# A change to a kernel

A Trainium2 kernel in raw Bass. Each change is traced through the code before it is run; then its result is given, and at the end why.

## The inputs

From the reference program:

~~~python
D_MODEL = 1024
BATCH = 1
SEQ = 512
DEPTH = 1
D_MIX = D_MODEL
D_LRU = D_MIX // 2
LRU_HEADS = 8
LRU_HEAD_DIM = D_LRU // LRU_HEADS
CONV_WIDTH = 4
LRU_C = 8.0
D_FOURIER = D_MIX - D_LRU
FOURIER_GROUPS = 4
FOURIER_GROUP_DIM = D_FOURIER // FOURIER_GROUPS
D_IN_PROJ = 2 * D_LRU + D_FOURIER
N_EXPERTS = 16
CAPACITY_FACTOR = 2
D_FF_EXPERT = 2 * D_MODEL
EPS = 1e-6
CHUNK = 64
LEFT_CHUNKS = 8
BAND_CHUNKS = LEFT_CHUNKS + 1
BAND = BAND_CHUNKS * CHUNK
N_HEADS = 8
HEAD_DIM = 64
ATTN_WIDTH = N_HEADS * HEAD_DIM
MAX_REL = 128
N_REL = CHUNK + MAX_REL
ATTN_SCALE = 1.0 / math.sqrt(HEAD_DIM)
NEG_INF = -1e30
SSM_WIDTH = 512
SSM_GROUP = 16
SSM_GROUPS = SSM_WIDTH // SSM_GROUP
SSM_STATE = 64
DT_MIN = 0.001
DT_MAX = 0.1
NORM_EPS = 1e-6
IN_COLS = 4 * ATTN_WIDTH + 2 * SSM_WIDTH + 2 * D_MODEL
SPLITS = list(np.cumsum([ATTN_WIDTH, ATTN_WIDTH, ATTN_WIDTH, ATTN_WIDTH, SSM_WIDTH, SSM_WIDTH, D_MODEL])[:])
_drawn_inputs = setup_inputs
def setup_inputs(seed=0):
    out = dict(first_inputs(seed))
    for name, value in second_inputs(seed + 1).items():
        if name != "x":
            out[name + "_2"] = value
    return out
def setup_inputs(seed=0):
    import zlib
    import numpy as np
    out = dict(_drawn_inputs(seed))
    spreads = {}
    factors = {'norm1_g': 3.136,
     'conv_b': 2.914,
     'lru_ba_f': 8.0,
     'lru_bx_f': 8.0,
     'lru_ba_b': 8.0,
     'lru_bx_b': 8.0,
     'norm2_g': 3.665,
     'normf_g': 2.712,
     'norm_gain_2': 8.0,
     'rel_bias_2': 8.0,
     'ssm_a_re_2': 64.0,
     'ssm_a_im_2': 64.0,
     'ssm_log_dt_2': 64.0,
     'ssm_b_re_2': 64.0,
     'ssm_b_im_2': 64.0,
     'ssm_c_re_2': 64.0,
     'ssm_c_im_2': 64.0,
     'b_glu_2': 53.947,
     'gate_bias_2': 40.359,
     'final_gain_2': 7.792}
    for name, (base, spread) in spreads.items():
        noise = np.random.default_rng([zlib.crc32(name.encode()), seed]).standard_normal(out[name].shape)
        drawn = base * np.exp(spread * noise) if base else spread * noise
        out[name] = __import__('jax').numpy.asarray(drawn.astype(out[name].dtype))
    for name, factor in factors.items():
        out[name] = (out[name] * factor).astype(out[name].dtype)
    return out
~~~

## The kernel

This version passes the check below. Parts that the changes do not touch are left out, as marked.

~~~python
from contextlib import ExitStack
import numpy as np
import concourse.bass as bass
from concourse import mybir
f32, f32r = mybir.dt.float32, mybir.dt.float32r
ALU = mybir.AluOpType
ACT = mybir.ActivationFunctionType
AX = mybir.AxisListType.X
P = 128
S = 512
D = 1024
TT = S // P
KT = D // P
LRU = D // 2
CT = LRU // P
CONV = 4
CONV_LEFT = CONV // 2
NE = 16
CAP = 2 * S // NE
FF = 2 * D
EPS = 1e-6
GELU_C = 0.7978845608028654
# ... lines 23 to 28 stand in the diff
GRP, SG, NS = 32, 16, 64
T8 = P // SG
NCH = S // T8
GP = GRP // 2
CGP = GP // CT
# ... lines 34 to 39 left out
SBUF = 53200
UNIT = 2048
RING = 12
RING2 = 3
# ... lines 44 to 46 left out
WIDE_RING = RING // 2
EARLY = 3
MOE_RING = WIDE_RING + EARLY
# ... lines 50 to 55 stand in the diff
        ("a_re", GP), ("a_im", GP), ("log_dt", GP), ("skip", CT), ("rb_far", HEADS),
        ("w_router", KT * 2 * NE), ("g2w", KT)]
# ... lines 58 to 66 left out
class Jobs:
    def __init__(self, bank_full, unit_used):
        self.bank_full, self.unit_used = bank_full, unit_used
        self.uses, self.told, self.of, self.turn = [0] * 8, [0] * 8, {}, 0
    def add(self, name, bank=None, unit=None):
        if bank is None:
            bank = self.turn
            self.turn = (self.turn + 1) % 8
        if unit is None:
            self.told[bank] += 1
            end = (self.bank_full[bank], self.told[bank])
        else:
            end = (self.unit_used, unit + 1)
        self.of[name] = (bank, self.uses[bank], end)
        self.uses[bank] += 1
    def bank(self, name):
        return self.of[name][0]
    def before(self, name):
        return self.of[name][1]
    def end(self, name):
        return self.of[name][2]
def build(nc, x, cols_d, cst_d, wbd_d, w_in, dft_s, w_out, w_gate, w_up, w_down, gf_d, w_in2, relp,
          bc_d, w_glu, w_ao, w_so, w_out2, gfin_d, out, u_dram, y_dram, x_dram, l_dram):
    with ExitStack() as ctx:
        base = (nc.sbuf_base + 31) // 32 * 32
        ends = {}
        def area(name, off, *shape, parts=P, dtype=f32):
            n = int(np.prod(shape))
            assert off >= 0 and off + n <= SBUF, (name, off + n)
            ends[name] = off + -(-n // 8) * 8
            v = nc.alloc_sbuf_tensor_at(name, [P, n], dtype, offset=base + 4 * off)[0:parts, :]
            if len(shape) == 1:
                return v
            letters = "abcd"[:len(shape)]
            return v.rearrange(f"p ({' '.join(letters)}) -> p {' '.join(letters)}",
                               **dict(zip(letters[1:], shape[1:])))
        def area_r(name, off, *shape):
            return area(name, off, *shape, dtype=f32r)
        def flat(v):
            return v.rearrange("p a b -> p (a b)")
# ... lines 107 to 116 left out
        stat = area("stat", ends["cst"], 64)
# ... lines 118 to 121 left out
        ident, dft, slotrow = cst[:, 0:P], cst[:, P:3 * P], cst[:, 3 * P:3 * P + CAP]
        group_of = cst[:, 3 * P + CAP:NCST]
        def col(name, i=0, n=1):
            return cols[:, COL[name] + i:COL[name] + i + n]
# ... lines 126 to 150 left out
        score = area("score", ends["xg"], S, parts=NE)
# ... lines 152 to 160 left out
        qT = area("qT", 0 * UNIT, CT, S)
        kT = area("kT", 1 * UNIT, CT, S)
        v_s = area("v_s", 2 * UNIT, TT, LRU)
        zaT = area("zaT", 3 * UNIT, CT, S)
        zsT = area("zsT", 11 * UNIT, CT, S)
# ... lines 166 to 173 stand in the diff
        rotc = area("rotc", ends["pT"], GP, NCH)
        rots = area("rots", ends["rotc"], GP, NCH)
# ... lines 176 to 183 left out
        lagsb = area("lagsb", ends["uT"], T8 - 1 + T8, SG)
        diag = area("diag", ends["lagsb"], SG)
# ... lines 186 to 190 left out
        st = area("st", ends["wc"], 2, CGP, P)
# ... lines 192 to 201 left out
        za_lo, y_lo, ys_lo, ga_lo = (area_r(f"{n}_lo", ends[n] - w * S, w, S)
                                     for n, w in (("zaT", CT), ("qT", CT), ("kT", CT), ("gaT", KT)))
# ... lines 204 to 209 stand in the diff
        ring_full = [sem(f"ring_full{s}") for s in range(RING)]
        moe_full = [sem(f"moe_full{s}") for s in range(MOE_RING)]
# ... lines 212 to 233 left out
        l_out, toep_in = sem("l_out"), sem("toep_in")
# ... lines 235 to 240 left out
        max_ready, exp_ready, prob_ready = sem("max_ready"), sem("exp_ready"), sem("prob_ready")
# ... lines 242 to 245 left out
        jobs = Jobs(bank_full, unit_used)
# ... lines 247 to 252 left out
        jobs.turn = 0
# ... lines 254 to 288 left out
        M = MOE_END
        jobs.turn = 0
        for n in range(12):
            jobs.add(f"proj{n}", unit=M + n // 2 if n % 2 else None)
        for u in range(2):
            for t in range(TT):
# ... lines 295 to 322 stand in the diff
                jobs.add(f"{what}{n}", unit=M + 20 + u if n == n0 + 3 else None)
        for o in range(8):
            jobs.add(f"fin{o}", unit=M + 29 if o == 7 else None)
        def full(eng, name):
            eng.wait_ge(*jobs.end(name))
        def was_read(eng, name):
            eng.wait_ge(bank_read[jobs.bank(name)], jobs.before(name) + 1)
# ... lines 330 to 336 stand in the diff
        def loaded(eng, unit):
            s = slot_of(unit)
# ... lines 339 to 345 stand in the diff
        split_units = [*in_units, *range(7, B1_UNITS), *range(M, M + 30)]
        split_tiles = [f"{n}{k}" for n, w in (("xT", KT), ("four", 2), ("mix", CT), ("lru", CT), ("yT", KT), ("za", CT), ("y", CT),
                                              ("ys", CT), ("ga", KT)) for k in range(w)]
        split_tiles = [h for t in split_tiles for h in ([t + "_0", t + "_1"] if t[:4] == "four" else [t])]
# ... lines 350 to 365 left out
            return v[:, 0:NDFT] if unit == 7 else v
        def view_r(v, inner):
# ... lines 368 to 373 stand in the diff
            def load(unit, src, inner):
# ... lines 375 to 382 stand in the diff
            for t in range(TT):
                sp.dma_start(xres[:, t, :], x[t * P:(t + 1) * P, :]).then_inc(x_in[t], 16)
# ... lines 385 to 389 left out
            sp.dma_start(ring[7][:, 0:NDFT], dft_s).then_inc(ring_full[7], 16)
            w_out_m = w_out.rearrange("(m p) n -> p m n", p=P)
            for u, m in enumerate((4, 6, 0, 2)):
                if u >= 2:
                    sp.wait_ge(unit_used, in_units[2 + u] + 1)
                load(8 + u, w_out_m[:, m:m + 2, :], D)
            sp.wait_ge(unit_used, 8)
            def load_expert(e, m, dst, arrived):
                if m < KT:
                    w, j = (w_gate, w_up)[m % 2], m // 2
                    src = w[bass.ds(e, 1), 2 * j * P:(2 * j + 2) * P, :].rearrange("a (p i) n -> p (a i n)", i=2)
                else:
                    j = m - KT
                    src = w_down[bass.ds(e, 1), 4 * j * P:(4 * j + 4) * P, :].rearrange("a (p i) n -> p (a i n)", i=4)
                sp.dma_start(dst, src).then_inc(arrived, 16)
            for n in range(E_UNITS):
                if n < WIDE_RING:
                    s = FIRST[n]
                    sp.wait_ge(unit_used, (7, 7, 9, 7, 9, B1_UNITS - 1)[s] + 1)
                elif n == WIDE_RING:
                    sp.wait_ge(unit_used, B1_UNITS)
                elif n == WIDE_RING + 1:
                    sp.wait_ge(*jobs.end("logitT"))
                elif n >= MOE_RING:
                    sp.wait_ge(unit_used, B1_UNITS + n - MOE_RING + 1)
                load_expert(0, n, moe_ring[n % MOE_RING], moe_full[n % MOE_RING])
            with sp.Fori(0, NE // TURN) as i:
                for r in range(TURN):
                    for m in range(E_UNITS):
                        n = (r + 1) * E_UNITS + m
                        sp.wait_ge(unit_used, i * (TURN * E_UNITS) + (B1_UNITS + n - MOE_RING + 1))
# ... lines 421 to 423 left out
            for u, c in enumerate(order):
                load(MOE_END + u, w2[:, :, 256 * c:256 * c + 256], 256)
                if u == RING2 - 1:
                    for t in range(TT):
# ... lines 428 to 434 stand in the diff
                load(MOE_END + 20 + u, k_w[:, :, c:c + 512], 512)
            for i in range(4):
                load(MOE_END + 26 + i, w_out2.rearrange("(m p) n -> p m n", p=P)[:, 2 * i:2 * i + 2, :], D)
            for o in range(2 * TT):
                t, h = o // 2, slice(o % 2 * 512, o % 2 * 512 + 512)
                sp.wait_ge(final_ready, o + 1)
                sp.dma_start(out[t * P:(t + 1) * P, h], xres[:, t, h]).then_inc(stored, 16)
            sp.wait_ge(stored, 16 * 2 * TT)
        @block.tensor
        def _(pe):
            def start(name, **kw):
                b = jobs.bank(name)
                if jobs.before(name):
                    pe.wait_ge(bank_read[b], jobs.before(name))
                return bank[b]
            def finish(name, ins):
                who, _ = jobs.end(name)
                ins.then_inc(who, 1)
# ... lines 453 to 699 left out
            for u in range(2):
                split(M + 6 + u)
                w = both(M + 6 + u, 256)
                for t in range(TT):
# ... lines 704 to 707 left out
                    finish(f"v{u}_{t}", last)
            for n in range(4, 12):
                was_read(pe, f"proj{n}")
# ... lines 711 to 744 stand in the diff
                    b = start(f"{name}_{c}")
                    for g in range(CGP):
                        last = pe.transpose(b[:, g * P:(g + 1) * P], wext[:, i, g, 0:P], ident)
                    finish(f"{name}_{c}", last)
            def ssm_lags(c):
                pe.wait_ge(bbd_ready, 1)
                pe.wait_ge(wc_ready, c + 1)
                b = start(f"lags_{c}")
                for ri in range(2):
                    for g in range(CGP):
                        last = pe.matmul(b[32 * g:32 * g + 32, 0:P], bbd[:, ri, c * CGP + g, :], wc[:, ri, g, 0:P],
                                         start=(ri == 0), stop=(ri == 1))
                finish(f"lags_{c}", last)
            def ssm_states(c):
                pe.wait_ge(u_in, 16 * T8)
                was_read(pe, f"st_re_{c}")
                was_read(pe, f"st_im_{c}")
                b = start(f"state{c}")
                for ri in range(2):
                    for g in range(CG):
                        r = 64 * (g % 2)
                        at = ri * 256 + (g // 2) * NCH
                        last = pe.matmul(b[r:r + 64, at:at + NCH], st[:, ri, g // 2, r:r + 64], ubuf[:, c, g, :],
                                         start=True, stop=True)
                finish(f"state{c}", last)
            def ssm_out(c):
                pe.wait_ge(states_ready, c + 1)
                pe.wait_ge(toep_in, 16 * T8 * (c + 1))
                b = start(f"ssm{c}")
                for g in range(CGP):
                    far = [(wc[:, ri, g, SG:SG + P], hbd[:, ri, g, :, :].rearrange("p a b -> p (a b)"))
                           for ri in range(2)]
                    pe.matmul(b[:, g * P:(g + 1) * P], *far[0], start=True, stop=False)
                    for n in (2 * g, 2 * g + 1):
                        pe.matmul(b[:, n * NCH:(n + 1) * NCH], toep[:, n, :], ubuf[:, c, n, :],
# ... lines 780 to 805 stand in the diff
                split(M + 20 + u)
# ... lines 807 to 810 left out
        def _(act_e):
            steps = [0]
            def link(ins):
                steps[0] += 1
                ins.then_inc(act_step, 1)
                act_e.wait_ge(act_step, steps[0])
            act_e.dma_start(cst, cst_d).then_inc(cst_in, 16)
            act_e.dma_start(cols, cols_d).then_inc(cols_in, 16)
            def squares(n0, first=None):
                for t in range(TT):
                    if first is not None:
                        first(t)
                    act_e.activation(nrm[:, t, :], xres[:, t, :], ACT.Square,
                                     accum_out=stat[:, n0 + t:n0 + t + 1]).then_inc(square_sum, 1)
# ... lines 825 to 828 left out
            def copy_out(name, dst, src=None):
                full(act_e, name)
                read(name, act_e.activation(dst, bank[jobs.bank(name)][:, :] if src is None else src, ACT.Copy))
            def weights_hi(unit):
# ... lines 833 to 839 left out
                elif unit in (M, M + 1):
                    s = B2_HI[unit - M]
                    act_e.wait_ge(unit_used, last_of[s // 2] + 1)
# ... lines 843 to 845 left out
            def tile_hi(dst, src, **kw):
                act_e.activation(dst, src, ACT.Copy, **kw).then_inc(hi_ready, 1)
# ... lines 848 to 955 left out
            with act_e.Fori(0, NE) as e:
# ... lines 957 to 968 left out
                act_e.activation(flat(gselT), bank[1][:, :], ACT.Copy).then_inc(bank_read[1], 1)
# ... lines 970 to 974 left out
            for t in range(TT):
# ... lines 976 to 978 left out
                act_e.activation(spare[2 * (t % 2)], xres[:, t, :], ACT.Square, scale=D ** -0.5,
                                 accum_out=stat[:, 24 + t:25 + t]).then_inc(x_sums, 1)
# ... lines 981 to 983 left out
                act_e.activation(spare[2 * (t % 2) + 1], nrm[:, t, :], ACT.Square, scale=D ** -0.5,
                                 accum_out=stat[:, 32 + t:33 + t]).then_inc(gained_sums, 1)
            scaled_hi("yT", "gb2")
            act_e.wait_ge(prep_in, 1)
            act_e.activation(prep[:, 0, :], col("log_dt", 0, GP), ACT.Exp).then_inc(prep_exp, 1)
            act_e.wait_ge(prep_in, 2)
            act_e.activation(prep[:, 3, :], prep[:, 1, :], ACT.Exp).then_inc(prep_exp, 1)
            act_e.activation(prep[:, 4, :], prep[:, 1, :], ACT.Exp, scale=float(T8)).then_inc(prep_exp, 1)
# ... lines 992 to 999 left out
            for n in range(12):
# ... lines 1001 to 1004 left out
                else:
                    copy_out(f"proj{n}", (qT if n < 8 else kT)[:, n % 4, :])
            for u in range(2):
                weights_hi(M + u + 7)
# ... lines 1009 to 1022 stand in the diff
                    src = bank[jobs.bank(name)][:, :]
                    if g < 2 * CT:
                        dst = (zaT if g < CT else zsT)[:, g % CT, :]
                        act_e.activation(dst, src, ACT.Tanh, scale=0.5).then_inc(th_ready, 1)
                    else:
                        j = g - 2 * CT
                        dst = (gaT if j < KT else gsT)[:, j % KT, :]
# ... lines 1030 to 1044 stand in the diff
                    copy_out(f"ssm{c}", flat(ybuf))
# ... lines 1046 to 1052 stand in the diff
                    for c in cs:
                        act_e.wait_ge(ygelu_in, c + 1)
# ... lines 1055 to 1058 left out
            weights_hi(M + 21)
            weights_hi(M + 22)
# ... lines 1061 to 1067 stand in the diff
            weights_hi(M + 23)
            for c in range(CT):
# ... lines 1070 to 1078 left out
            for o in range(2 * TT):
                was_read(act_e, f"fin{o}")
                h = slice(o % 2 * 512, o % 2 * 512 + 512)
                act_e.activation(nrm[:, o // 2, h], xres[:, o // 2, h], ACT.Square, scale=D ** -0.5,
                                 accum_out=stat[:, 40 + o:41 + o]).then_inc(square_sum, 1)
        @block.gpsimd
        def _(pool):
            steps = [0]
            def link(ins):
                steps[0] += 1
                ins.then_inc(pool_step, 1)
                pool.wait_ge(pool_step, steps[0])
            def roots(n0, count0):
                for t in range(TT):
# ... lines 1093 to 1095 left out
                    pool.tensor_tensor(stat[:, n0 + 4 + t:n0 + 5 + t], c, stat[:, 62:63], ALU.pow).then_inc(root_mean, 1)
# ... lines 1097 to 1109 left out
            for t in range(TT):
# ... lines 1111 to 1116 left out
                pool.tensor_tensor(g, g, stat[:, 62:63], ALU.pow).then_inc(root_mean, 1)
            for t in range(TT):
                c = stat[:, 28 + t:29 + t]
                pool.tensor_tensor(c, c, stat[:, 62:63], ALU.pow).then_inc(x_root, 1)
# ... lines 1121 to 1131 left out
            for t in range(T8):
                pool.dma_start(ubuf[(T8 - 1 - t) * SG:(T8 - t) * SG, :, :, :].rearrange("h c g j -> h (c g) j"),
# ... lines 1134 to 1140 stand in the diff
                cs = slice(c * CGP, (c + 1) * CGP)
                def steps_of(pw):
                    return pw[:, cs, ts].unsqueeze(3).to_broadcast([P, CGP, ts.stop - ts.start, SG])
# ... lines 1144 to 1160 left out
            for c in range(CT):
                was_read(pool, f"lags_{c}")
                pool.dma_start(l_dram[c], lagsb.rearrange("p d c -> p (d c)")).then_inc(l_out, 16)
                pool.wait_ge(l_out, 16 * (c + 1))
                row = (2 * T8 - 1) * SG
                for t in range(T8):
                    pool.dma_start(toep[t * SG:(t + 1) * SG, :, :],
                                   bass.AP(tensor=l_dram.tensor, offset=c * P * row + t * SG,
                                           ap=[[row, SG], [SG * row, CG], [1, P]])).then_inc(toep_in, 16)
# ... lines 1170 to 1172 left out
                was_read(pool, f"ssm{c}")
                for t in range(T8):
# ... lines 1175 to 1183 stand in the diff
                pool.wait_ge(square_sum, 2 * TT + 2 * t + 1)
                link(pool.tensor_scalar(c, stat[:, 40 + 2 * t:41 + 2 * t], 1.0, EPS, ALU.mult, ALU.add))
                pool.wait_ge(square_sum, 2 * TT + 2 * t + 2)
                link(pool.tensor_tensor(c, c, stat[:, 41 + 2 * t:42 + 2 * t], ALU.add))
                pool.tensor_tensor(stat[:, 52 + t:53 + t], c, stat[:, 62:63], ALU.pow).then_inc(root_mean, 1)
        @block.vector
        def _(dve):
            steps = [0]
            def link(ins):
                steps[0] += 1
                ins.then_inc(dve_step, 1)
                dve.wait_ge(dve_step, steps[0])
            def tt(out_, a, b, op):
                return dve.tensor_tensor(out_, a, b, op)
            def stt(out_, a, s, b, op0, op1):
                return dve.scalar_tensor_tensor(out_, a, s, b, op0, op1)
# ... lines 1200 to 1208 left out
            def tile_lo(tile, dst, src, hi):
                high_stands(dve, tile)
                tt(dst, src, hi, ALU.subtract).then_inc(lo_ready, 1)
# ... lines 1212 to 1220 left out
            tt(kneg, kneg, col("lam", 0, 2 * CT), ALU.max).then_inc(halves, 1)
# ... lines 1222 to 1515 left out
            def input_table(c):
                cs = slice(c * CGP, (c + 1) * CGP)
                def steps_of(pw):
                    return pw[:, cs, 0:T8].unsqueeze(3).to_broadcast([P, CGP, T8, SG])
                def chans_of(v):
                    return v[:, cs, :].unsqueeze(2).to_broadcast([P, CGP, T8, SG])
                wr, wi = (wext[:, i, :, :].rearrange("p g (t c) -> p g t c", t=T8) for i in range(2))
                s = tmp[:, 1, :].rearrange("p (g t c) -> p g t c", g=CGP, t=T8)
                tt(wr, steps_of(pw_re), chans_of(bc[:, 0, :, :]), ALU.mult)
                link(tt(s, steps_of(pw_im), chans_of(bc[:, 1, :, :]), ALU.mult))
                link(tt(wr, wr, s, ALU.subtract))
                tt(wi, steps_of(pw_re), chans_of(bc[:, 1, :, :]), ALU.mult)
                link(tt(s, steps_of(pw_im), chans_of(bc[:, 0, :, :]), ALU.mult))
                tt(wi, wi, s, ALU.add).then_inc(wext_ready, 1)
            def states(c):
                cs = slice(c * CGP, (c + 1) * CGP)
                name = f"state{c}"
                full(dve, name)
                b = bank[jobs.bank(name)]
                vr, vi = (b[:, i * 256:(i + 1) * 256].rearrange("p (g j) -> p g j", g=CGP) for i in range(2))
                t0, t1, t2, t3 = (tmp[:, i // 2, i % 2 * 256:i % 2 * 256 + 256].rearrange("p (g j) -> p g j", g=CGP)
                                  for i in range(4))
                rc, rs = rotc[:, cs, :], rots[:, cs, :]
                tt(t0, vr, rc, ALU.mult)
                tt(t1, vi, rs, ALU.mult)
                tt(t2, vi, rc, ALU.mult)
                tt(t3, vr, rs, ALU.mult).then_inc(bank_read[jobs.bank(name)], 1)
                was_read(dve, name)
                tt(t0, t0, t1, ALU.add)
                link(tt(t2, t2, t3, ALU.subtract))
                for g in range(CGP):
                    dc = mag8[:, c * CGP + g:c * CGP + g + 1].to_broadcast([P, NCH])
                    dve.tensor_tensor_scan(t1[:, g, :], dc, t0[:, g, :], 0.0, ALU.mult, ALU.add)
                    last = dve.tensor_tensor_scan(t3[:, g, :], dc, t2[:, g, :], 0.0, ALU.mult, ALU.add)
                link(last)
                tt(t0, t1, rc, ALU.mult)
                link(tt(t2, t3, rs, ALU.mult))
                for a in range(2):
                    q = slice(64 * a, 64 * a + 64)
                    last = tt(hbd[q, 0, :, a, 1:NCH], t0[q, :, 0:NCH - 1], t2[q, :, 0:NCH - 1], ALU.subtract)
                link(last)
                tt(t0, t1, rs, ALU.mult)
                link(tt(t2, t3, rc, ALU.mult))
                for a in range(2):
                    q = slice(64 * a, 64 * a + 64)
# ... lines 1561 to 1566 stand in the diff
            weights_lo(M + 8)
            dve.wait_ge(rel_in, 16 * HEADS)
            link(dve.memset(relb[0:CHUNK, :, 0:CHUNK], -1e30))
            def gelu_end(c):
# ... lines 1571 to 1599 stand in the diff
                        tile_lo(f"za{c}", za_lo[:, c, :], zaT[:, c, :], za_hi[:, c, :])
                for n in range(2):
                    g = 2 * i + n
                    if g < 2 * CT:
                        name = f"gate{g}"
# ... lines 1605 to 1624 stand in the diff
                        y, s = yT[:, c, :], tmp[:, c % 2, :]
                        dve.wait_ge(y_in, 16)
                        link(tt(s, y, y, ALU.mult))
                        link(dve.tensor_scalar(s, s, GELU_A, 1.0, ALU.mult, ALU.add))
                        tt(s, s, y, ALU.mult).then_inc(ygelu_in, 1)
                    for c in cs:
# ... lines 1631 to 1640 stand in the diff
                was_read(dve, f"gate{2 * CT + d}")
                read(name, stt(gaT[:, d, :], gaT[:, d, :], 1.0, bank[jobs.bank(name)][:, :], ALU.add, ALU.mult))
# ... lines 1643 to 1647 left out
            for c in range(CT):
# ... lines 1649 to 1655 left out
                stt(ysT[:, c, :].rearrange("p (j t) -> p t j", t=T8), tmp[:, 1, :].rearrange("p (t j) -> p t j", t=T8),
                    0.25, zsT[:, c, :].rearrange("p (j t) -> p t j", t=T8), ALU.mult, ALU.mult).then_inc(glu_ready, 1)
# ... lines 1658 to 1716 left out
        "skip": tiles(f["ssm_d_2"][0]),
# ... lines 1718 to 1762 left out
~~~

## The check

Each version is built for the chip and then run in the instruction-level simulator with its race detector on. The run must end, and the outputs must be finite and agree with the reference within bounds. A version can fail by a data race, a semaphore race, a deadlock, NaN or inf, wrong values, a read of memory that it has not written, or a refusal by the build. The simulator fills memory that was never written with NaN and refuses most reads of bytes that still belong to an earlier tile. The race detector takes semaphore waits and drains, with what follows from them, as order. Queue order serves between TensorE's matmuls and transposes, except in the row-tile case below; on another engine it does not order a compute instruction's write after an earlier compute instruction's read, whatever the distance. It also counts as data races, when nothing orders them, two engines on one PSUM bank and 32-partition quadrant, reads included; two matmuls from different row tiles of one tiling mode into one bank and quadrant; and two Pool instructions in which different Q7 cores both read or both write the same 16 partitions, the cores being counted from each operand's start partition. A wait on an engine's compute instruction covers its earlier compute instructions. Most reads of SBUF or PSUM bytes last written under another tensor's name are refused, padding included.

## Change 1, to the kernel above

~~~diff
--- before.py
+++ after.py
@@ -23,6 +23,7 @@
 GELU_A = 0.044715
 LRU_C = 8.0
 HEADS, DH = 8, 64
+PAIRS = HEADS // 2
 NREL, CHUNK = 192, 64
 SCALE = DH ** -0.5
 REL = 256
@@ -50,6 +51,9 @@
 TURN = 3
 FIRST = (0, 1, 3, 2, 4, 5)
 B2_RING, B2_HI = (4, 5, 8), (9, 10)
+B2_SLOTS = [4, 5, 8] * 2 + [4, 5] * 5 + [4, 5, 8] * 4 + [4, 5]
+HEAD_UNITS = range(8, 16)
+SLOT8_BACK = 18
 MOE_END = B1_UNITS + NE * E_UNITS
 COLS = [("g1", KT), ("g2", KT), ("gb2", KT), ("conv_w", CONV * CT), ("conv_b", CT),
         ("bias_lru", 4 * CT), ("lam", 2 * CT), ("b_glu", KT), ("gate_b", 2 * KT),
@@ -166,8 +170,12 @@
         gaT = area("gaT", 6 * UNIT, KT, S)
         assert ends["gaT"] <= RING * UNIT
         hi_b2 = [ring_r[s] for s in B2_HI]
-        att = area("att", RING * UNIT, TT, S)
-        relb = area("relb", ends["att"], HEADS, REL)
+        att_a = area("att_a", RING * UNIT, 10 * P)
+        att_b = area("att_b", ends["att_a"], 6 * P)
+        att_c = area("att_c", 8 * UNIT, 4 * P)
+        pT_b = area("pT_b", ends["att_c"], 10 * P)
+        assert ends["pT_b"] <= 9 * UNIT
+        relb = area("relb", ends["att_b"], HEADS, REL)
         assert ends["relb"] <= ends["xres"]
         pT = area("pT", Z, 10 * P)
         gfin = area("gfin", Z, D)
@@ -204,6 +212,12 @@
         assert ends["ga_hi"] <= ends["bbd"]
         yT = qT
         ysT = kT
+        pTs = (pT, pT_b)
+        ATT = [[(att_a, 0), (att_a, P), (att_a, 3 * P), (att_a, 6 * P)],
+               [(att_c, 3 * P), (att_b, 4 * P), (att_c, 0), (att_b, 0)]]
+        def att_tile(h, q):
+            v, at = ATT[h % 2][q]
+            return v[:, at:at + (q + 1) * P]
         bank = [ctx.enter_context(nc.psum_tensor(f"bank{b}", [P, 512], f32)) for b in range(8)]
         def sem(name):
             return ctx.enter_context(nc.semaphore(name))
@@ -295,28 +309,37 @@
                 jobs.add(f"v{u}_{t}", unit=M + 6 + u if t == TT - 1 else None)
         GELU_STEP = 2 * CT + 2
         STEPS = 12
+        SCORE_TILES = [((0, 3),), ((1, 3),), ((0, 2), (0, 0)), ((1, 2), (1, 0)), ((0, 1), (1, 1))]
+        SCORE_AT = {t: (b, sum((q + 1) * P for _, q in tiles[:n])) for b, tiles in enumerate(SCORE_TILES)
+                    for n, t in enumerate(tiles)}
+        for b in range(5):
+            jobs.add(f"score0_{b}", b)
+        for n, name in enumerate(("st_re", "st_im")):
+            jobs.add(f"{name}_0", 5 + n)
         for i in range(STEPS):
-            if i == 0:
-                for q in range(TT):
-                    jobs.add(f"score0_{q}")
+            odd = i % 2
+            if i == HEADS:
+                jobs.turn = 5
             for n in range(2):
-                jobs.add(f"gate{2 * i + n}", unit=M + 8 + i if n else None)
-            if i % 2 == 1 and i < 2 * CT:
-                jobs.add(f"lags_{i // 2}")
-            if i < HEADS:
-                for b in range(3):
-                    jobs.add(f"probT{i}_{b}")
-                if i + 1 < HEADS:
-                    for q in range(TT):
-                        jobs.add(f"score{i + 1}_{q}")
-                jobs.add(f"pv{i}")
-            if i % 2 == 0 and 2 <= i <= 2 * CT:
-                jobs.add(f"ssm{i // 2 - 1}")
-            if i % 2 == 0 and i < 2 * CT:
-                for name in ("st_re", "st_im"):
-                    jobs.add(f"{name}_{i // 2}")
-            if i % 2 == 1 and i < 2 * CT:
-                jobs.add(f"state{i // 2}")
+                jobs.add(f"gate{2 * i + n}", ((5, 6), (7, 5))[odd][n] if i < HEADS else None, M + 8 + i if n else None)
+            if odd and i < HEADS:
+                p = i // 2
+                for a, b, at in ((0, 0, 0), (1, 0, 3), (0, 1, 1), (1, 1, 4), (0, 2, 2), (1, 2, 7)):
+                    jobs.add(f"probT{2 * p + a}_{b}", at)
+                jobs.add(f"lags_{p}", 6)
+                jobs.add(f"pv{p}", 7)
+                if p + 1 < PAIRS:
+                    for b in range(5):
+                        jobs.add(f"score{p + 1}_{b}", b)
+            if not odd and i <= HEADS:
+                c = i // 2
+                if 0 < c < CT:
+                    for n, name in enumerate(("st_re", "st_im")):
+                        jobs.add(f"{name}_{c}", n)
+                if c:
+                    jobs.add(f"ssm{c - 1}", 2)
+                if c < CT:
+                    jobs.add(f"state{c}", 3)
         last_units = [("ao", 0), ("glu", 0), ("glu", 4), ("ao", 4), ("so", 0), ("so", 4)]
         for u, (what, n0) in enumerate(last_units):
             for n in range(n0, n0 + 4):
@@ -330,7 +353,7 @@
         def read(name, ins):
             ins.then_inc(bank_read[jobs.bank(name)], 1)
         def slot_of(unit):
-            return unit % RING if unit < MOE_END else B2_RING[(unit - MOE_END) % RING2]
+            return unit % RING if unit < MOE_END else B2_SLOTS[unit - MOE_END]
         moe_ring = [wide[s] for s in FIRST] + early
         last_of = {s: MOE_END - MOE_RING + (i - NE * E_UNITS) % MOE_RING for i, s in enumerate(FIRST)}
         loads_b1 = [sum(u % RING == s for u in range(B1_UNITS)) for s in range(RING)]
@@ -339,7 +362,7 @@
             if unit < MOE_END:
                 n = unit // RING + 1
             else:
-                n = loads_b1[s] + (unit - MOE_END) // RING2 + 1
+                n = loads_b1[s] + B2_SLOTS[:unit - MOE_END + 1].count(s)
             eng.wait_ge(ring_full[s], 16 * n)
         def view(unit, inner):
             return ring[slot_of(unit)].rearrange("p (k n) -> p k n", n=inner)
@@ -368,6 +391,14 @@
             return v.rearrange("p (k n) -> p k n", n=inner)
         def both(unit, inner):
             return view_r(hi_of(unit), inner), view_r(ring_r[slot_of(unit)], inner)
+        def top_of(a, q):
+            return stat[:, (40, 0)[a] + q:(41, 1)[a] + q]
+        def sum_of(a, q):
+            return stat[:, (44, 4)[a] + q:(45, 5)[a] + q]
+        def sums_of(a):
+            return stat[:, (44, 4)[a]:(48, 8)[a]]
+        def one_over(a):
+            return stat[:, (56, 8)[a]:(60, 12)[a]]
         block = ctx.enter_context(nc.Block())
         @block.sync
         def _(sp):
@@ -375,8 +406,11 @@
                 s = slot_of(unit)
                 if unit >= MOE_END:
                     v = unit - MOE_END
-                    last = last_of[s // 2] if v < RING2 else unit - RING2
+                    past = [k for k in range(v) if B2_SLOTS[k] == s]
+                    last = MOE_END + past[-1] if past else last_of[s // 2]
                     sp.wait_ge(unit_used, last + 1)
+                    if v == SLOT8_BACK:
+                        sp.wait_ge(*jobs.end(f"pv{PAIRS - 1}"))
                 elif unit >= RING:
                     sp.wait_ge(unit_used, unit - RING + 1)
                 sp.dma_start(view(unit, inner), src).then_inc(ring_full[s], 16)
@@ -428,7 +462,7 @@
                         sp.wait_ge(between, t + 1)
                         sp.dma_start(x_dram[t * P:(t + 1) * P, :], xres[:, t, :]).then_inc(x_saved, 16)
             sp.wait_ge(x_saved, 16 * TT)
-            sp.wait_ge(*jobs.end(f"pv{HEADS - 1}"))
+            sp.wait_ge(*jobs.end(f"pv{PAIRS - 1}"))
             sp.dma_start(xres, x_dram.rearrange("(t p) n -> p t n", p=P)).then_inc(x_back, 16)
             k_ao, k_glu, k_so = (w.rearrange("(k p) n -> p k n", p=P) for w in (w_ao, w_glu, w_so))
             for u, (k_w, c) in enumerate(((k_ao, 0), (k_glu, 512), (k_glu, 0), (k_ao, 512), (k_so, 0), (k_so, 512))):
@@ -711,34 +745,37 @@
             for u in range(2):
                 for t in range(TT):
                     was_read(pe, f"v{u}_{t}")
-            def head_scores(h):
-                r = 64 * (h % 2)
-                for q in range(TT):
-                    b = start(f"score{h}_{q}")
-                    nk = (q + 1) * P
-                    finish(f"score{h}_{q}", pe.matmul(b[:, 0:nk], qT[r:r + 64, h // 2, q * P:(q + 1) * P],
-                                                      kT[r:r + 64, h // 2, 0:nk], start=True, stop=True))
-            def head_probs(h):
-                pe.wait_ge(prob_ready, h + 1)
+            def pair_scores(p):
+                for b in range(5):
+                    start(f"score{p}_{b}")
+                for a, q in ((0, 2), (1, 2), (0, 0), (1, 1), (0, 3), (1, 3), (0, 1), (1, 0)):
+                    b, at = SCORE_AT[a, q]
+                    nk, r = (q + 1) * P, 64 * a
+                    last = pe.matmul(bank[b][:, at:at + nk], qT[r:r + 64, p, q * P:(q + 1) * P],
+                                     kT[r:r + 64, p, 0:nk], start=True, stop=True)
+                    if (a, q) in ((0, 0), (0, 3), (1, 3), (0, 1), (1, 0)):
+                        finish(f"score{p}_{b}", last)
+            def pair_probs(p):
+                pe.wait_ge(prob_ready, 2 * p + 2)
                 for piece, kts in enumerate(((0,), (1,), (2, 3))):
-                    b = start(f"probT{h}_{piece}")
-                    c = 0
-                    for kt in kts:
-                        for q in range(kt, TT):
-                            last = pe.transpose(b[:, c:c + P], att[:, q, kt * P:(kt + 1) * P], ident)
-                            c += P
-                    finish(f"probT{h}_{piece}", last)
-            def head_values(h):
-                r = 64 * (h % 2)
-                b = start(f"pv{h}")
-                for piece in range(3):
-                    was_read(pe, f"probT{h}_{piece}")
-                for q in range(TT):
-                    for kt in range(q + 1):
-                        at = ((0, 4, 7, 9)[kt] + q - kt) * P
-                        last = pe.matmul(b[r:r + 64, q * P:(q + 1) * P], v_s[:, kt, h * DH:(h + 1) * DH],
-                                         pT[:, at:at + P], start=(kt == 0), stop=(kt == q))
-                finish(f"pv{h}", last)
+                    for h in (2 * p, 2 * p + 1):
+                        b = start(f"probT{h}_{piece}")
+                        c = 0
+                        for kt in kts:
+                            for q in range(kt, TT):
+                                last = pe.transpose(b[:, c:c + P], att_tile(h, q)[:, kt * P:(kt + 1) * P], ident)
+                                c += P
+                        finish(f"probT{h}_{piece}", last)
+            def pair_values(p):
+                b = start(f"pv{p}")
+                for kt in range(TT):
+                    at, n = (0, 4, 7, 9)[kt] * P, (TT - kt) * P
+                    for h in (2 * p, 2 * p + 1):
+                        r = 64 * (h % 2)
+                        was_read(pe, f"probT{h}_{min(kt, 2)}")
+                        last = pe.matmul(b[r:r + 64, S - n:S], v_s[:, kt, h * DH:(h + 1) * DH],
+                                         pTs[h % 2][:, at:at + n], start=(kt == 0), stop=(kt == TT - 1))
+                finish(f"pv{p}", last)
             def ssm_tables(c):
                 pe.wait_ge(wext_ready, c + 1)
                 for i, name in enumerate(("st_re", "st_im")):
@@ -780,26 +817,28 @@
                                   start=False, stop=False)
                     last = pe.matmul(b[:, g * P:(g + 1) * P], *far[1], start=False, stop=True)
                 finish(f"ssm{c}", last)
+            pair_scores(0)
+            ssm_tables(0)
             for i in range(STEPS):
-                if i == 0:
-                    head_scores(0)
                 unit = M + 8 + i
                 split(unit)
                 for n in range(2):
                     project(f"gate{2 * i + n}", both(unit, 256), n * P, h_both, KT)
-                if i % 2 == 1 and i < 2 * CT:
-                    ssm_lags(i // 2)
-                if i < HEADS:
-                    head_probs(i)
-                    if i + 1 < HEADS:
-                        head_scores(i + 1)
-                    head_values(i)
-                if i % 2 == 0 and 2 <= i <= 2 * CT:
-                    ssm_out(i // 2 - 1)
-                if i % 2 == 0 and i < 2 * CT:
-                    ssm_tables(i // 2)
-                if i % 2 == 1 and i < 2 * CT:
-                    ssm_states(i // 2)
+                if i % 2 == 1 and i < HEADS:
+                    p = i // 2
+                    pair_probs(p)
+                    ssm_lags(p)
+                    pair_values(p)
+                    if p + 1 < PAIRS:
+                        pair_scores(p + 1)
+                if i % 2 == 0 and i <= HEADS:
+                    c = i // 2
+                    if 0 < c < CT:
+                        ssm_tables(c)
+                    if c:
+                        ssm_out(c - 1)
+                    if c < CT:
+                        ssm_states(c)
             operands = {"ao": ("za", (za_hi, za_lo)), "glu": ("y", (y_hi, y_lo)), "so": ("ys", (ys_hi, ys_lo))}
             for u, (what, n0) in enumerate(last_units):
                 tile, rows = operands[what]
@@ -1009,14 +1048,18 @@
                 for t in range(TT):
                     name = f"v{u}_{t}"
                     copy_out(name, v_s[:, t, 256 * u:256 * u + 256], bank[jobs.bank(name)][:, 0:256])
+            def state_rows(c):
+                for ri, name in enumerate(("st_re", "st_im")):
+                    copy_out(f"{name}_{c}", flat(st[:, ri, :, :]))
+            state_rows(0)
             for i in range(STEPS):
-                if i < HEADS:
-                    for q in range(TT):
-                        nk = (q + 1) * P
-                        act_e.wait_ge(max_ready, TT * i + q + 1)
-                        act_e.activation(att[:, q, 0:nk], att[:, q, 0:nk], ACT.Exp, bias=stat[:, 40 + q:41 + q],
-                                         accum_out=stat[:, 44 + q:45 + q]).then_inc(exp_ready, 1)
                 weights_hi(M + 9 + i)
+                if i % 2 == 0 and i < HEADS:
+                    for a in range(2):
+                        for q in range(TT):
+                            act_e.wait_ge(max_ready, TT * (i + a) + q + 1)
+                            act_e.activation(att_tile(a, q), att_tile(a, q), ACT.Exp, bias=top_of(a, q),
+                                             accum_out=sum_of(a, q)).then_inc(exp_ready, 1)
                 for n in range(2):
                     name, g = f"gate{2 * i + n}", 2 * i + n
                     full(act_e, name)
@@ -1030,15 +1073,15 @@
                         if j == KT:
                             full(act_e, f"ssm{CT - 1}")
                         read(name, act_e.activation(dst, src, ACT.Tanh, scale=0.5, bias=hbias[:, 24 + j:25 + j]))
-                if i < HEADS:
+                if i % 2 == 1 and i < HEADS:
                     for b in range(3):
-                        w = (4, 3, 3)[b] * P
-                        name = f"probT{i}_{b}"
-                        copy_out(name, pT[:, (0, 4, 7)[b] * P:(0, 4, 7)[b] * P + w], bank[jobs.bank(name)][:, 0:w])
-                if i % 2 == 0 and i < 2 * CT:
-                    for ri, name in enumerate(("st_re", "st_im")):
-                        copy_out(f"{name}_{i // 2}", flat(st[:, ri, :, :]))
-                if i % 2 == 0 and 2 <= i <= 2 * CT:
+                        w, at = (4, 3, 3)[b] * P, (0, 4, 7)[b] * P
+                        for h in (i - 1, i):
+                            name = f"probT{h}_{b}"
+                            copy_out(name, pTs[h % 2][:, at:at + w], bank[jobs.bank(name)][:, 0:w])
+                if i % 2 == 0 and 0 < i < HEADS:
+                    state_rows(i // 2)
+                if i % 2 == 0 and 0 < i <= HEADS:
                     c = i // 2 - 1
                     if c:
                         act_e.wait_ge(y_out, 16 * T8 * c)
@@ -1046,7 +1089,7 @@
                 if i == HEADS:
                     act_e.wait_ge(states_ready, CT)
                     for c in range(CT):
-                        was_read(act_e, f"pv{2 * c + 1}")
+                        was_read(act_e, f"pv{c}")
                         tile_hi(za_hi[:, c, :], zaT[:, c, :])
                 if i in (GELU_STEP, GELU_STEP + 1):
                     cs = range(2 * (i - GELU_STEP), 2 * (i - GELU_STEP) + 2)
@@ -1061,7 +1104,7 @@
             for n in range(CT):
                 name = f"glu{n}"
                 if n == 0:
-                    full(act_e, f"score{HEADS - 1}_{TT - 1}")
+                    full(act_e, f"score{PAIRS - 1}_3")
                 full(act_e, name)
                 read(name, act_e.activation(ysT[:, n, :], bank[jobs.bank(name)][:, :], ACT.Tanh, scale=0.25,
                                             bias=hbias[:, 16 + CT + n:17 + CT + n]))
@@ -1134,7 +1177,7 @@
                                u_dram[:, t, :].rearrange("(q h) j -> h q j", h=SG)).then_inc(u_in, 16)
             def output_table(c):
                 if c:
-                    was_read(pool, f"score1_{TT - 1}")
+                    was_read(pool, "score0_1")
                     scratch = flat(relb[:, 0:2, :])
                 else:
                     scratch = flat(ybuf)
@@ -1175,9 +1218,9 @@
                     pool.dma_start(y_dram[c * P:(c + 1) * P, t, :].rearrange("(g c) j -> c g j", c=SG),
                                    ybuf[t * SG:(t + 1) * SG, :, :]).then_inc(y_out, 16)
             pool.wait_ge(y_out, 16 * T8 * CT)
-            full(pool, f"score{HEADS - 1}_{TT - 1}")
+            full(pool, f"score{PAIRS - 1}_3")
             pool.dma_start(yT, y_dram.rearrange("(c p) t j -> p c (t j)", p=P)).then_inc(y_in, 16)
-            full(pool, f"pv{HEADS - 1}")
+            full(pool, f"pv{PAIRS - 1}")
             pool.dma_start(gfin, gfin_d.partition_broadcast(P)).then_inc(gfin_in, 16)
             for t in range(TT):
                 c = stat[:, 48 + t:49 + t]
@@ -1561,6 +1604,14 @@
                     last = tt(hbd[q, 1, :, a, 1:NCH], t0[q, :, 0:NCH - 1], t2[q, :, 0:NCH - 1], ALU.add)
                 last.then_inc(states_ready, 1)
                 dve.wait_ge(states_ready, c + 1)
+            def lag_rows(c):
+                name = f"lags_{c}"
+                full(dve, name)
+                if c:
+                    dve.wait_ge(l_out, 16 * c)
+                b = bank[jobs.bank(name)]
+                stt(lagsb[:, T8 - 1, :], diag, col("skip", c), b[:, 0:SG], ALU.mult, ALU.add)
+                read(name, dve.tensor_copy(lagsb[:, T8:, :].rearrange("p d c -> p (d c)"), b[:, SG:P]))
             weights_lo(M + 6)
             input_table(0)
             weights_lo(M + 7)
@@ -1571,29 +1622,44 @@
                 dve.wait_ge(ytanh, c + 1)
                 stt(yT[:, c, :], tmp[:, c % 2, :], 1.0, yT[:, c, :], ALU.add, ALU.mult).then_inc(y_ready, 1)
                 dve.wait_ge(y_ready, c + 1)
+            def scores_out(p, a):
+                h = 2 * p + a
+                for q in range(TT):
+                    b, at = SCORE_AT[a, q]
+                    name, nk, dst = f"score{p}_{b}", (q + 1) * P, att_tile(a, q)
+                    full(dve, name)
+                    near = min(nk, REL)
+                    if nk > near:
+                        dve.tensor_scalar(dst[:, 0:nk - near], bank[b][:, at:at + nk - near], SCALE, col("rb_far", h),
+                                          ALU.mult, ALU.add)
+                    moved = stt(dst[:, nk - near:nk], bank[b][:, at + nk - near:at + nk], SCALE,
+                                relb[:, h, 0:near][:, ::-1], ALU.mult, ALU.add)
+                    if (a, q) in ((0, 3), (1, 3), (0, 2), (1, 2), (1, 1)):
+                        read(name, moved)
+                        was_read(dve, name)
+                    else:
+                        link(moved)
+                    dve.tensor_reduce(top_of(a, q), dst, AX, ALU.max, negate=True).then_inc(max_ready, 1)
+            def probabilities(p, a):
+                dve.wait_ge(exp_ready, TT * (2 * p + a + 1))
+                link(dve.reciprocal(one_over(a), sums_of(a)))
+                for q in range(TT):
+                    last = dve.tensor_scalar(att_tile(a, q), att_tile(a, q), one_over(a)[:, q:q + 1], None, ALU.mult)
+                last.then_inc(prob_ready, 1)
             for i in range(STEPS):
-                if i < HEADS:
-                    if i:
-                        full(dve, f"probT{i - 1}_2")
-                    for q in range(TT):
-                        name, nk = f"score{i}_{q}", (q + 1) * P
-                        full(dve, name)
-                        b = bank[jobs.bank(name)]
-                        near = min(nk, REL)
-                        if nk > near:
-                            dve.tensor_scalar(att[:, q, 0:nk - near], b[:, 0:nk - near], SCALE, col("rb_far", i),
-                                              ALU.mult, ALU.add)
-                        read(name, stt(att[:, q, nk - near:nk], b[:, nk - near:nk], SCALE, relb[:, i, 0:near][:, ::-1],
-                                       ALU.mult, ALU.add))
-                        was_read(dve, name)
-                        dve.tensor_reduce(stat[:, 40 + q:41 + q], att[:, q, 0:nk], AX, ALU.max,
-                                          negate=True).then_inc(max_ready, 1)
-                    for q in range(TT):
-                        nk = (q + 1) * P
-                        dve.wait_ge(exp_ready, TT * i + q + 1)
-                        link(dve.reciprocal(stat[:, 56 + q:57 + q], stat[:, 44 + q:45 + q]))
-                        last = dve.tensor_scalar(att[:, q, 0:nk], att[:, q, 0:nk], stat[:, 56 + q:57 + q], None, ALU.mult)
-                    last.then_inc(prob_ready, 1)
+                if i % 2 == 0 and 0 < i <= HEADS:
+                    p, name = i // 2 - 1, f"pv{i // 2 - 1}"
+                    full(dve, name)
+                    was_read(dve, f"gate{p}")
+                    z = zaT[:, p, :]
+                    read(name, stt(z, bank[jobs.bank(name)][:, :], 0.5, z, ALU.mult, ALU.mult))
+                if i % 2 == 0 and i < HEADS:
+                    for a in range(2):
+                        scores_out(i // 2, a)
+                    for a in range(2):
+                        probabilities(i // 2, a)
+                if i % 2 == 1 and i < HEADS:
+                    states(i // 2)
                 weights_lo(M + 9 + i)
                 if i == HEADS:
                     for c in range(CT):
@@ -1605,20 +1671,12 @@
                         dst = (zaT if g < CT else zsT)[:, g % CT, :]
                         dve.wait_ge(th_ready, g + 1)
                         read(name, stt(dst, dst, 1.0, bank[jobs.bank(name)][:, :], ALU.add, ALU.mult))
-                if i % 2 == 1 and i < 2 * CT:
-                    c, name = i // 2, f"lags_{i // 2}"
-                    full(dve, name)
-                    if c:
-                        dve.wait_ge(l_out, 16 * c)
-                    b = bank[jobs.bank(name)]
-                    stt(lagsb[:, T8 - 1, :], diag, col("skip", c), b[:, 0:SG], ALU.mult, ALU.add)
-                    read(name, dve.tensor_copy(lagsb[:, T8:, :].rearrange("p d c -> p (d c)"), b[:, SG:P]))
-                if i < HEADS:
-                    name, r = f"pv{i}", slice(64 * (i % 2), 64 * (i % 2) + 64)
-                    full(dve, name)
-                    was_read(dve, f"gate{i // 2}")
-                    z = zaT[r, i // 2, :]
-                    read(name, stt(z, bank[jobs.bank(name)][r, :], 0.5, z, ALU.mult, ALU.mult))
+                if i % 2 == 1 and i < HEADS:
+                    c = i // 2
+                    lag_rows(c)
+                    if c + 1 < CT:
+                        full(dve, f"st_im_{c}")
+                        input_table(c + 1)
                 if i in (GELU_STEP, GELU_STEP + 1):
                     cs = range(2 * (i - GELU_STEP), 2 * (i - GELU_STEP) + 2)
                     for c in cs:
@@ -1631,10 +1689,6 @@
                         gelu_end(c)
                     for c in cs:
                         tile_lo(f"y{c}", y_lo[:, c, :], yT[:, c, :], y_hi[:, c, :])
-                if i % 2 == 1 and i < 2 * CT:
-                    states(i // 2)
-                    if i // 2 + 1 < CT:
-                        input_table(i // 2 + 1)
             def attention_out(d):
                 name = f"ao{d}"
                 full(dve, name)
~~~

### Trace

1. The diff, hunk by hunk.
- Constants: PAIRS = 4, B2_SLOTS (30 entries), HEAD_UNITS, SLOT8_BACK = 18.
- Areas: att becomes att_a (10P), att_b (6P) and att_c (4P, in slot 8); pT_b (10P) also goes in slot 8. relb follows att_b. pTs, ATT and att_tile are added.
- Jobs: scores go to banks 0–4 and st to 5/6, then 0/1. Gates take 5/6 or 7/5, probT takes 0, 3, 1, 4, 2, 7, lags 6, pv 7, ssm 2, state 3.
- slot_of, loaded and load count through B2_SLOTS. Unit 18 also waits for pv3.
- top_of, sum_of and one_over use stat columns 40.., 44.., 56.. and 0.., 4.., 8...
- PE: pair_scores, pair_probs, pair_values, and a new step order.
- ACT: state_rows, exps for two heads on even steps, probT copies on odd steps.
- Pool: the waits are renamed.
- DVE: scores_out, probabilities, lag_rows, and a new step order.

2. Space and tiles. att_a and att_b total 16P = 2048 elements, the size of the old att, so relb stays where it was. Slot 8 holds 4P + 10P = 1792 of 2048. Even-head tiles start at 0, P, 3P and 6P with lengths P, 2P, 3P and 4P. Odd-head tiles are att_c 0–3P and 3P–4P, and att_b 0–4P and 4P–6P. None overlap.

3. Slot 8. B2_SLOTS puts units 2 and 5 there, then unit 18 (16 and 17 are slots 4 and 5). Does DVE write att_c while unit 5 is still an operand? scores_out waits for score0 banks, which PE issues after proj10 and proj11, so unit 5 has been used. On return, `if v == SLOT8_BACK: sp.wait_ge(*jobs.end(f"pv{PAIRS - 1}"))` follows the last reads of pT_b and att_c. pv3 needs units only up to M+16, so no cycle arises. The load fills all 2048 elements. `B2_SLOTS[:...].count(s)` counts one increment of 16 per load. This closes.

4. Is bank order the same as PE order?
- Bank 3: score0_3, state0, probT1_0, score1_3, state1. PE runs pair_scores(0), ssm_states(0) at i=0, pair_probs(0) at i=1, pair_scores(1), then ssm_states(1) at i=2. These match.
- Bank 7: gate2, probT1_2, pv0, gate6. These match.
- Bank 6: st_im_0, gate1, lags_0, gate5. These match.
- At i=8 the turn is 5: gates on 5 and 6, ssm3 on bank 2, then 7 and 0. These match.

5. Does a cycle form? At i=0 ACT runs state_rows(0) first, freeing banks 5 and 6 for gate0 and gate1. DVE scores_out(0) frees bank 3, so state0 issues. At i=1 DVE runs states(0) before its gates, and state0 is already issued; this frees bank 3 for probT1_0. gate2 is then read, freeing bank 7 for probT1_2. ACT copies it, which lets pv0 start. pair_scores(1) needs probT reads on 0–4, all from ACT at i=1. At i=2 ssm_tables(1) waits for banks 0 and 1 from scores_out(1), which DVE reaches after pv0. Middle trip i=4 repeats this with p=1 and p=2. At i=8 pv3 is read first, and ACT then waits on it. No cycle is found.

6. Counts. max_ready reaches 4 per head, with DVE order a=0 then a=1; ACT waits `TT * (i + a) + q + 1`, so 1..8 at i=0 and 9..16 at i=2. probabilities waits for 4 and 8 at p=0, and 28 and 32 at p=3. prob_ready is 2p+2 before pair_probs. These agree.

7. Reuse.
- pT and pT_b are rewritten at i=3 after `probT2_0` is full, which PE issues after pv0.
- hbd is rewritten by states(1) after state1 is full, which follows ssm_out(0).
- st is rewritten by state_rows(1) after st_re_1 is full, which follows ssm_states(0).
- wext is rewritten after `full(dve, f"st_im_{c}")`.
- The Pool scratch over relb heads 0 and 1 waits for score0_1. That is tile (1, 3), the last DVE read of pair 0, so it covers the earlier ones.
All close.

8. Do DVE reads release banks too early? Bank 2 is read as (0,0) then (0,2), and (0,2) increments. Bank 3 is (1,0) then (1,2); bank 4 is (0,1) then (1,1). The increment is always on the last read. PE's finish sits on the last write of each bank: bank 2 at (0,0), bank 3 at (1,0), bank 4 at (0,1). These close.

9. pair_values. Each head writes its own 64 partitions, hence its own quadrants. `start=(kt == 0)` covers columns 0–511, and kt = 1, 2, 3 add on 384, 256 and 128 columns. The Trainium skill's PSUM page says `first_mm` clears only the quadrants written, so interleaving two heads is sound, and `stop` has no effect on the data. K is 128, so there are no row tiles here.

10. pair_scores. Operands are `qT[r:r + 64, ...]` and `kT[r:r + 64, ...]` with `r = 64 * a`. Head a=0 contracts on rows 0–63 and a=1 on rows 64–127, two row tiles of one tiling mode. The issue order with banks is:
(0,2) bank 2; (1,2) bank 3; (0,0) bank 2; (1,1) bank 4; (0,3) bank 0; (1,3) bank 1; (0,1) bank 4; (1,0) bank 3.
Banks 0 and 1 have one writer. Bank 2 is all row tile 0, bank 3 all row tile 64. Bank 4 is `((0, 1), (1, 1))`: (1,1) from row tile 64 writes columns 256–511, and (0,1) from row tile 0 writes columns 0–255. Both cover all 128 partitions, hence the same four quadrants.

11. Does anything order (1,1) before (0,1)? All five `start` waits come before the loop. Inside it no wait appears, only `finish` increments. The two matmuls between them, (0,3) and (1,3), go to other banks. Queue order gives (1,1) before (1,3) on row tile 64 and (0,3) before (0,1) on row tile 0, but no edge from row 64 to row 0. Distance in the queue therefore gives no stated order. The tensor engine page does report matmuls completing in issue order, but completion order does not keep two row tiles from writing one bank in the same cycle. The Trainium skill's PSUM page says different row tiles may not access one bank at the same time, that software must synchronize them, and that a collision gives an error or silently wrong sums. The check counts such a pair and refuses queue order across row tiles.

12. The replaced head_scores used one r per head with one bank per tile, so no mix existed inside a head. The mix in bank 4 is new, and occurs for p = 0, 1, 2, 3.

13. Weighing. Slots, banks, counts and buffer reuse close. The fault met first is in pair_scores(0): two row tiles write bank 4 on the same quadrants with only distance between them. It does not depend on the schedule. The remaining doubt is whether the two 512-column matmuls in between satisfy the detector. A data race is forecast.

Verdict before the run: it fails with a data race (chance of passing: 24 in 100).

### Result

The version failed with a data race.

~~~text
PsumBankConflict: PSUM bank conflict (core 0): PE WRITE(bank4) and the earlier PE WRITE(bank4) both use PSUM bank 4, partitions 0-31, and nothing orders them: the earlier instruction is PE instruction #3260 and engine PE is only synchronized with PE instructions through #3256. PSUM collision: two Tensor Engine matmuls from different row tiles (stationary operands at SBUF partitions 64 and 0, tiling mode 64x128) write the same PSUM bank quadrant (partitions 0-127 and 0-127) without ordering. The PE array runs different row tiles of one tiling mode concurrently; on trn2 this is NRT error 1004 (PSUM_COLLISION) at 4 or more fp32 columns per matmul and silently wrong sums at 1-2 columns.
Prior Instruction I-2734 :  PE Matmult out=[dt.float32@bank4_set+256:[[512, 128], [1, 256]]] in=[dt.float32@kT_127_set+131072:[[2048, 64], [1, 256]], dt.float32@qT_126_set+131200:[[2048, 64], [1, 128]]] start_tensor_calc=True stop_tensor_calc=True tile_size=(64, 128) tile_position=(64, 0) 
Current Instruction I-2737 :  PE Matmult out=[dt.float32@bank4_set:[[512, 128], [1, 256]]] in=[dt.float32@kT_127_set:[[2048, 64], [1, 256]], dt.float32@qT_126_set+128:[[2048, 64], [1, 128]]] start_tensor_calc=True stop_tensor_calc=True tile_size=(64, 128) tile_position=(0, 0)  update:S[bank_full4]++1
~~~

## Trying a fix

Steps 10 and 11 found it: I-2734 is tile (1, 1) from row tile 64, I-2737 tile (0, 1) from row tile 0, both writing bank4. PE #3260 lies beyond the synchronized #3256. A completion wait after (1, 1) must stand before (0, 1).

~~~diff
--- before.py
+++ after.py
@@ -752,4 +752,6 @@
                     b, at = SCORE_AT[a, q]
                     nk, r = (q + 1) * P, 64 * a
+                    if (a, q) == (0, 1):
+                        full(pe, f"score{p}_1")
                     last = pe.matmul(bank[b][:, at:at + nk], qT[r:r + 64, p, q * P:(q + 1) * P],
                                      kT[r:r + 64, p, 0:nk], start=True, stop=True)
~~~

The finish of score{p}_1 sits on (1, 3), issued after (1, 1) on the same row tile, so waiting for it covers the bank 4 write in every pair. It needs only matmuls already issued, adds no increment and moves no bank, so no cycle or count changes. Other banks keep one row tile and pair_values contracts over 128 rows. The remaining risk is a fault hidden behind the first, in left-out lines or reused stat columns. Chance of passing: 77 in 100.

The patched version passed the check.

The pass confirms that a wait on a completion after (1, 1) satisfies the check for all four pairs; the patched version was not run on a chip. The patch cures the fault and leaves the packing into five banks. It orders somewhat more than the fault needs: (0, 1) and (1, 0) now also wait for (1, 3). By the issue order, `score{p}_0`, finished by (0, 3), would cover (1, 1) as well; that place was not run.

## Why change 1 failed

The deciding rule is printed in the check and on the Trainium skill's PSUM page: different row tiles of one tiling mode may not write one bank and quadrant without synchronization. It goes by bank and quadrant, so disjoint columns do not help. Before the change each score tile had its own job, and within a head a single `r`, so no bank took both row tiles without a `start` wait between. The page confirms the hazard on trn2; whether these two would overlap in time behind two 512-column matmuls is not settled.

The trace in hindsight. The forecast was right, and steps 10 and 11 decided it. Step 13 left open "whether the two 512-column matmuls in between satisfy the detector"; the result says they do not. Step 11 did not claim that the two collide in time, only that the order is missing, and that is what was reported.

The first run stopped at this conflict, so it did not test the closings of steps 3 to 9. The patched version keeps the change's slots, bank choices, issue order, counts and release points, adds one wait, and passes, so its run bears those closings out as far as the check reaches. It does not test each of them alone.

To carry over. When matmuls that contract over fewer than 128 rows, from different start partitions, are packed into shared PSUM banks, list the row tile for every bank and quadrant. Two row tiles of one tiling mode in one need a wait or an explicit drain between them, or separate banks or quadrants; disjoint columns and matmuls issued in between do not satisfy the check.
